# Eight-expert two-layer MLP with biases and ReLU in fp16 matmuls

A Trainium2 kernel in Tile, and a series of changes to it. Each change is traced through the code, then its result is given.

The loop runs over eleven steps: step `s` traces `first_product(s)` for `s < 8` and `second_product(s - LAG)` for `s >= 3`, so each expert's hidden activations wait three steps in one of four `hT` slots. TensorE accumulates both products in PSUM; ScalarE applies `b1` and ReLU, a matmul with `ones1` adds `b2`, and VectorE transposes `x` in 32×32 blocks. Weights, most of `x` and the results of experts 0 to 5 move through the GpSimd queue, whose DMAs are kept in program order by `ordered` and, apart from `load_w1(0)` and the two bias loads ahead of the loop, issued from the list `ring`, which is popped only from its head. Experts 0 and 1 of `x` arrive through two fp32 tiles, `x32`, that share the tag `out` with the results. Tile inserts the waits between engines and gives each tag's slots out in order of first write.

## The reference

~~~python
import numpy as np
def setup_inputs():
    n_experts, capacity, hidden, expert_hidden = 8, 256, 512, 2048
    return {
        "x": np.random.randn(n_experts, capacity, hidden).astype(np.float32),
        "w1": np.random.randn(n_experts, hidden, expert_hidden).astype(np.float32),
        "w2": np.random.randn(n_experts, expert_hidden, hidden).astype(np.float32),
        "b1": np.random.randn(n_experts, expert_hidden).astype(np.float32),
        "b2": np.random.randn(n_experts, hidden).astype(np.float32),
    }
def reference(x: np.ndarray, w1: np.ndarray, w2: np.ndarray,
              b1: np.ndarray, b2: np.ndarray) -> np.ndarray:
    h = np.matmul(x, w1) + b1[:, np.newaxis, :]
    h = np.maximum(h, 0)
    return (np.matmul(h, w2) + b2[:, np.newaxis, :]).astype(np.float32)
import numpy as _np_drawn
_drawn = setup_inputs
def setup_inputs():
    _np_drawn.random.seed(5911908)
    return _drawn()
~~~

## The kernel

This version passes the check below.

~~~python
from contextlib import ExitStack
import concourse.bass as bass
import concourse.tile as tile
from concourse import bass_utils, mybir
from concourse._compat import with_exitstack
@with_exitstack
def kernel_body(
    ctx: ExitStack,
    tc: tile.TileContext,
    x: bass.AP,
    w1: bass.AP,
    w2: bass.AP,
    b1: bass.AP,
    b2: bass.AP,
    out: bass.AP,
):
    nc = tc.nc
    fp32 = mybir.dt.float32
    fp16 = mybir.dt.float16
    E, T, H = x.shape
    M = w1.shape[2]
    P = 128
    nTB = T // P
    nKC = H // P
    nJ = M // P
    B = 32
    nB = P // B
    LAG = 3
    REUSED = {E - 2: 2, E - 1: 3}
    LATE = range(E - 2)
    PARTS = {E - 2: ((0, 25, False), (25, 121, True), (121, 128, False))}
    nXF32 = 2
    X_LOADS = {2: 2, 4: 4}
    def ordered(ins):
        return tc.keep_in_program_order(ins)
    singles = ctx.enter_context(tc.tile_pool(name="singles", bufs=1))
    w1_pool = ctx.enter_context(tc.tile_pool(name="w1", bufs=3))
    w2_pool = ctx.enter_context(tc.tile_pool(name="w2", bufs=3))
    w2t_pool = ctx.enter_context(tc.tile_pool(name="w2t", bufs=1))
    x_pool = ctx.enter_context(tc.tile_pool(name="xp", bufs=1))
    xT_pool = ctx.enter_context(tc.tile_pool(name="xTp", bufs=2))
    hT_pool = ctx.enter_context(tc.tile_pool(name="hT", bufs=LAG + 1))
    out_pool = ctx.enter_context(tc.tile_pool(name="outp", bufs=E - 2))
    psum_h = ctx.enter_context(tc.tile_pool(name="psum_h", bufs=3, space=bass.MemoryType.PSUM))
    psum_o = ctx.enter_context(tc.tile_pool(name="psum_o", bufs=2, space=bass.MemoryType.PSUM))
    ones1 = singles.tile([1, P], fp16)
    b2_sb = singles.tile([1, E * H], fp16)
    b1_rows = singles.tile([E * nB, M // nB], fp32)
    b1T = singles.tile([P, nJ * B + nB - 1], fp32)
    x16 = [None] * E
    xT = [None] * E
    w1_sb = [None] * E
    w2_sb = [None] * E
    hT = [None] * E
    results = []
    pending = {}
    def load_x(first, n):
        R = n * T // P
        t = x_pool.tile([P, R, H], fp16, tag=f"x{first}", name=f"x{first}")
        ordered(nc.gpsimd.dma_start(
            out=t, in_=x[first : first + n].rearrange("e (p r) h -> (e p) r h", r=R)
        ))
        for i in range(n):
            x16[first + i] = (t, i * (P // n), R)
    def load_w1(e):
        w1_sb[e] = w1_pool.tile([P, nKC, M], fp16, tag="w1", name="w1sb")
        ordered(nc.gpsimd.dma_start(
            out=w1_sb[e], in_=w1[e].rearrange("(p kc) m -> p kc m", kc=nKC)
        ))
    def load_w2(e):
        src = w2[e].rearrange("(p j) h -> p j h", j=nJ)
        w2_sb[e] = []
        t = w2_pool.tile([P, nJ, H], fp16, tag="w2", name="w2sb")
        ordered(nc.gpsimd.dma_start(out=t, in_=src))
        w2_sb[e].append((0, nJ, t))
    def load_w2_piece(e, lo, hi):
        t = w2t_pool.tile([P, hi - lo, H], fp16, tag=f"w2_{lo}", name=f"w2_{lo}")
        src = w2[e].rearrange("(p j) h -> p j h", j=nJ)
        ordered(nc.gpsimd.dma_start(out=t, in_=src[:, lo:hi, :]))
        if w2_sb[e] is None:
            w2_sb[e] = []
        w2_sb[e].append((lo, hi, t))
    def transposes(e):
        t, p0, R = x16[e]
        n = R // nTB
        xT[e] = xT_pool.tile([P, nKC, T], fp16, tag="xT", name="xT")
        for g in range(T // R // B):
            src = t[p0 + B * g : p0 + B * (g + 1)]
            for b in range(nB):
                block = src[:, :, b * (H // nB) : (b + 1) * (H // nB)].rearrange(
                    "p (n tb) (i kc) -> p tb kc n i", tb=nTB, kc=nKC)
                out = xT[e][b * B : (b + 1) * B].rearrange(
                    "p kc (tb g i n) -> p tb g kc n i", tb=nTB, i=B, n=n)
                if n == 1:
                    nc.vector.transpose(out=out[:, :, g, :, 0, :], in_=block[:, :, :, 0, :])
                    continue
                for tb in range(nTB):
                    nc.vector.transpose(out=out[:, tb, g], in_=block[:, tb])
    def first_product(e):
        hT[e] = hT_pool.tile([P, nJ, T], fp16, tag="hT", name="hT")
        for j in range(nJ):
            bias_at = j * B + e * nB + nB - 1
            ph = psum_h.tile([P, T], fp32, tag="ph", name="ph")
            for kc in range(nKC):
                ordered(nc.tensor.matmul(
                    out=ph,
                    lhsT=w1_sb[e][:, kc, :].rearrange("p (q j) -> p q j", j=nJ)[:, :, j],
                    rhs=xT[e][:, kc, :],
                    start=(kc == 0),
                    stop=(kc == nKC - 1),
                ))
            nc.scalar.activation(
                out=hT[e][:, j, :],
                in_=ph,
                func=mybir.ActivationFunctionType.Relu,
                bias=b1T[:, bias_at : bias_at + 1],
                scale=1.0,
            )
            if j == nJ // 2 and e + 1 < E:
                transposes(e + 1)
    def flush(e):
        dst, src = pending.pop(e)
        ordered(nc.gpsimd.dma_start(out=dst, in_=src))
    def store(e, po):
        if e in REUSED:
            out_sb = results[REUSED[e]]
        else:
            results.append(out_pool.tile([P, nTB, H], fp32, tag="out", name="out"))
            out_sb = results[e]
        nc.vector.tensor_copy(out=out_sb[:, 0, :], in_=po[0])
        nc.scalar.copy(out=out_sb[:, 1, :], in_=po[1])
        dst = out[e].rearrange("(p tb) h -> p tb h", tb=nTB)
        if e in LATE:
            pending[e] = (dst, out_sb)
            return
        for p0, p1, scalar in PARTS.get(e, ((0, P, False),)):
            (nc.scalar if scalar else nc.sync).dma_start(out=dst[p0:p1], in_=out_sb[p0:p1])
    def second_product(e):
        po = []
        for tb in range(nTB):
            t = psum_o.tile([P, H], fp32, tag=f"po{tb}", name=f"po{tb}")
            po.append(t)
            ordered(nc.tensor.matmul(
                out=t, lhsT=ones1, rhs=b2_sb[0:1, e * H : (e + 1) * H], start=True, stop=False,
            ))
        for lo, hi, t in w2_sb[e]:
            for tb in range(nTB):
                for j in range(lo, hi):
                    ordered(nc.tensor.matmul(
                        out=po[tb],
                        lhsT=hT[e][:, j, tb * P : (tb + 1) * P],
                        rhs=t[:, j - lo, :],
                        start=False,
                        stop=(j == nJ - 1),
                    ))
        store(e, po)
    x32 = []
    for e in range(nXF32):
        x32.append(out_pool.tile([P, nTB, H], fp32, tag="out", name="x32"))
        nc.sync.dma_start(out=x32[e], in_=x[e].rearrange("(p tb) h -> p tb h", tb=nTB))
    load_w1(0)
    ordered(nc.gpsimd.dma_start(
        out=b2_sb,
        in_=b2.rearrange("e h -> (e h)").rearrange("(o f) -> o f", o=1),
    ))
    ordered(nc.gpsimd.dma_start(out=b1_rows, in_=b1.rearrange("e (b i) -> (e b) i", b=nB)))
    nc.vector.memset(ones1, 1.0)
    for e in range(nXF32):
        t = x_pool.tile([P, nTB, H], fp16, tag=f"x{e}", name=f"x{e}")
        nc.vector.tensor_copy(out=t, in_=x32[e])
        x16[e] = (t, 0, nTB)
        if e == 0:
            transposes(e)
    for b in range(nB):
        nc.vector.transpose(
            out=b1T[b * B : (b + 1) * B, nB - 1 - b : nB - 1 - b + nJ * B],
            in_=b1_rows.rearrange("r (i j) -> r j i", j=nJ),
        )
    ring = []
    for s in range(1, E + LAG - 1):
        if s < E:
            if s in X_LOADS:
                ring.append((s - 2, load_x, (s, X_LOADS[s])))
            ring.append((s - 2, load_w1, (s,)))
        if s >= LAG:
            ring.append((s - 2, load_w2, (s - LAG,)))
    for lo, hi in ((0, 8), (8, 12), (12, 16)):
        ring.append((0, load_w2_piece, (E - 1, lo, hi)))
    for e in LATE:
        ring.append((e + LAG + 1, flush, (e,)))
    for s in range(E + LAG):
        while ring and ring[0][0] <= s:
            _, put, args = ring.pop(0)
            put(*args)
        if s < E:
            first_product(s)
        if s >= LAG:
            second_product(s - LAG)
    assert not ring and not pending
_INS = ['x', 'w1', 'w2', 'b1', 'b2']
_OUTS = [((8, 256, 512), 'float32')]
def kernel(**inputs):
    import numpy as _np
    import concourse.bacc as _bacc
    import concourse.tile as _tile
    from concourse import mybir as _mybir
    from concourse.bass_utils import run_bass_kernel_spmd as _run
    nc = _bacc.Bacc("TRN2", target_bir_lowering=False, num_devices=1)
    arrays, args = {}, []
    for name in _INS:
        a = _np.ascontiguousarray(inputs[name])
        if a.dtype.kind in "iu":
            a = a.astype(_np.int64)
        arrays[f"in_{name}_dram"] = a
        args.append(nc.dram_tensor(f"in_{name}_dram", a.shape, _mybir.dt.from_np(a.dtype), kind="ExternalInput").ap())
    for i, (shape, dtype) in enumerate(_OUTS):
        dt = _mybir.dt.from_np(_np.dtype(dtype))
        args.append(nc.dram_tensor(f"out_{i}_dram", shape, dt, kind="ExternalOutput").ap())
    with _tile.TileContext(nc) as tc:
        kernel_body(tc, *args)
    r = _run(nc, [arrays], core_ids=[0])
    got = tuple(r.results[0][f"out_{i}_dram"] for i in range(len(_OUTS)))
    return got[0]
~~~

## The check

Each version is built for the chip and then run in the instruction-level simulator with its race detector on. The run must end, and the outputs must be finite and agree with the reference within bounds. A version can fail by a data race (a PSUM bank conflict among them), a semaphore race, a deadlock, NaN or inf, wrong values, a read of memory that it has not written, or a refusal by the build. The simulator fills memory that was never written with NaN and refuses most reads of bytes that still belong to an earlier tile. Tile gives a tile its slot at its first write; tiles of one tag take their slots in the order in which the code first writes them, while other ready work may be reordered; a deadlock over slots is found when the kernel is built.

## Change 1, to the kernel above

This one passes the check and is taken as given; a later change starts from it.

~~~diff
--- before.py
+++ after.py
@@ -26,9 +26,8 @@
     B = 32
     nB = P // B
     LAG = 3
-    REUSED = {E - 2: 2, E - 1: 3}
     LATE = range(E - 2)
-    PARTS = {E - 2: ((0, 25, False), (25, 121, True), (121, 128, False))}
+    PARTS = {}
     nXF32 = 2
     X_LOADS = {2: 2, 4: 4}
     def ordered(ins):
@@ -36,11 +35,10 @@
     singles = ctx.enter_context(tc.tile_pool(name="singles", bufs=1))
     w1_pool = ctx.enter_context(tc.tile_pool(name="w1", bufs=3))
     w2_pool = ctx.enter_context(tc.tile_pool(name="w2", bufs=3))
-    w2t_pool = ctx.enter_context(tc.tile_pool(name="w2t", bufs=1))
     x_pool = ctx.enter_context(tc.tile_pool(name="xp", bufs=1))
     xT_pool = ctx.enter_context(tc.tile_pool(name="xTp", bufs=2))
     hT_pool = ctx.enter_context(tc.tile_pool(name="hT", bufs=LAG + 1))
-    out_pool = ctx.enter_context(tc.tile_pool(name="outp", bufs=E - 2))
+    out_pool = ctx.enter_context(tc.tile_pool(name="outp", bufs=E))
     psum_h = ctx.enter_context(tc.tile_pool(name="psum_h", bufs=3, space=bass.MemoryType.PSUM))
     psum_o = ctx.enter_context(tc.tile_pool(name="psum_o", bufs=2, space=bass.MemoryType.PSUM))
     ones1 = singles.tile([1, P], fp16)
@@ -52,7 +50,6 @@
     w1_sb = [None] * E
     w2_sb = [None] * E
     hT = [None] * E
-    results = []
     pending = {}
     def load_x(first, n):
         R = n * T // P
@@ -67,19 +64,11 @@
         ordered(nc.gpsimd.dma_start(
             out=w1_sb[e], in_=w1[e].rearrange("(p kc) m -> p kc m", kc=nKC)
         ))
-    def load_w2(e):
+    def load_w2(e, pieces=((0, nJ),)):
         src = w2[e].rearrange("(p j) h -> p j h", j=nJ)
-        w2_sb[e] = []
-        t = w2_pool.tile([P, nJ, H], fp16, tag="w2", name="w2sb")
-        ordered(nc.gpsimd.dma_start(out=t, in_=src))
-        w2_sb[e].append((0, nJ, t))
-    def load_w2_piece(e, lo, hi):
-        t = w2t_pool.tile([P, hi - lo, H], fp16, tag=f"w2_{lo}", name=f"w2_{lo}")
-        src = w2[e].rearrange("(p j) h -> p j h", j=nJ)
-        ordered(nc.gpsimd.dma_start(out=t, in_=src[:, lo:hi, :]))
-        if w2_sb[e] is None:
-            w2_sb[e] = []
-        w2_sb[e].append((lo, hi, t))
+        w2_sb[e] = w2_pool.tile([P, nJ, H], fp16, tag="w2", name="w2sb")
+        for lo, hi in pieces:
+            ordered(nc.gpsimd.dma_start(out=w2_sb[e][:, lo:hi], in_=src[:, lo:hi]))
     def transposes(e):
         t, p0, R = x16[e]
         n = R // nTB
@@ -122,11 +111,7 @@
         dst, src = pending.pop(e)
         ordered(nc.gpsimd.dma_start(out=dst, in_=src))
     def store(e, po):
-        if e in REUSED:
-            out_sb = results[REUSED[e]]
-        else:
-            results.append(out_pool.tile([P, nTB, H], fp32, tag="out", name="out"))
-            out_sb = results[e]
+        out_sb = out_pool.tile([P, nTB, H], fp32, tag="out", name="out")
         nc.vector.tensor_copy(out=out_sb[:, 0, :], in_=po[0])
         nc.scalar.copy(out=out_sb[:, 1, :], in_=po[1])
         dst = out[e].rearrange("(p tb) h -> p tb h", tb=nTB)
@@ -143,13 +128,14 @@
             ordered(nc.tensor.matmul(
                 out=t, lhsT=ones1, rhs=b2_sb[0:1, e * H : (e + 1) * H], start=True, stop=False,
             ))
-        for lo, hi, t in w2_sb[e]:
+        half = nJ // 2 if e == E - 1 else nJ
+        for lo in range(0, nJ, half):
             for tb in range(nTB):
-                for j in range(lo, hi):
+                for j in range(lo, lo + half):
                     ordered(nc.tensor.matmul(
                         out=po[tb],
                         lhsT=hT[e][:, j, tb * P : (tb + 1) * P],
-                        rhs=t[:, j - lo, :],
+                        rhs=w2_sb[e][:, j, :],
                         start=False,
                         stop=(j == nJ - 1),
                     ))
@@ -184,8 +170,7 @@
             ring.append((s - 2, load_w1, (s,)))
         if s >= LAG:
             ring.append((s - 2, load_w2, (s - LAG,)))
-    for lo, hi in ((0, 8), (8, 12), (12, 16)):
-        ring.append((0, load_w2_piece, (E - 1, lo, hi)))
+    ring.append((E + LAG - 3, load_w2, (E - 1, ((0, nJ // 2), (nJ // 2, nJ)))))
     for e in LATE:
         ring.append((e + LAG + 1, flush, (e,)))
     for s in range(E + LAG):
~~~

## Change 2, on top of change 1

This one passes the check and is taken as given; a later change starts from it.

~~~diff
--- before.py
+++ after.py
@@ -3,6 +3,7 @@
 import concourse.tile as tile
 from concourse import bass_utils, mybir
 from concourse._compat import with_exitstack
+from concourse.masks import make_identity
 @with_exitstack
 def kernel_body(
     ctx: ExitStack,
@@ -119,7 +120,11 @@
             pending[e] = (dst, out_sb)
             return
         for p0, p1, scalar in PARTS.get(e, ((0, P, False),)):
-            (nc.scalar if scalar else nc.sync).dma_start(out=dst[p0:p1], in_=out_sb[p0:p1])
+            ordered((nc.scalar if scalar else nc.sync).dma_start(out=dst[p0:p1], in_=out_sb[p0:p1]))
+        if e == E - 1:
+            marks = singles.tile([16, 16, P], fp32)
+            for m in range(1, 17):
+                ordered(nc.sync.dma_start(out=marks[:m, m - 1, : 8 * m], in_=x[0, :m, : 8 * m]))
     def second_product(e):
         po = []
         for tb in range(nTB):
~~~

## Change 3, to the kernel above

~~~diff
--- before.py
+++ after.py
@@ -40,7 +40,7 @@
     x_pool = ctx.enter_context(tc.tile_pool(name="xp", bufs=1))
     xT_pool = ctx.enter_context(tc.tile_pool(name="xTp", bufs=2))
     hT_pool = ctx.enter_context(tc.tile_pool(name="hT", bufs=LAG + 1))
-    out_pool = ctx.enter_context(tc.tile_pool(name="outp", bufs=E - 2))
+    out_pool = ctx.enter_context(tc.tile_pool(name="outp", bufs=E))
     psum_h = ctx.enter_context(tc.tile_pool(name="psum_h", bufs=3, space=bass.MemoryType.PSUM))
     psum_o = ctx.enter_context(tc.tile_pool(name="psum_o", bufs=2, space=bass.MemoryType.PSUM))
     ones1 = singles.tile([1, P], fp16)
~~~

The change raises `bufs` of `out_pool` from `E - 2` to `E` and keeps `REUSED`, `results` and `w2t_pool` as they are. Two things are to be checked: whether the per-partition sizes of all SBUF pools, with two more 4 KiB slots, sum to no more than the usable space, and whether each tile rewritten through `REUSED` has first been read by its `flush`.

Per partition, `w1` and `w2` hold three 16 KiB slots each, 96 KiB. `w2t` holds 8 + 4 + 4 KiB for its three tags, `xp` 2 + 2 + 4 + 8 KiB, `xTp` two slots of 2 KiB and `hT` four of 8 KiB. These make 164 KiB, or 167,936 bytes. `singles` adds 256 + 8,192 + 2,048 + 2,060 = 12,556 bytes, since a one-row tile still reserves its bytes on every partition.

The Trainium skill, page "SBUF — State Buffer", gives 224 KiB per partition less 16 KiB of DMA-descriptor scratch, so about 212,800 bytes. About 32,300 remain for `outp`, the last SBUF pool opened. One `out` tile is 2 × 512 fp32 values, 4,096 bytes, and `bufs=E` asks for eight: 32,768 bytes. The request exceeds the space by over 400 bytes even without padding.

For the second place, step 7 pops flushes 2 and 3, and `store(6)` and `store(7)` rewrite `results[2]` and `results[3]` in steps 9 and 10. That order is right, but the pool cannot be placed when the kernel is built.

Verdict: the build refuses it.

Result: the version was refused by the build.

~~~text
ValueError: Not enough space for pool "outp" with 32 kb per partition, max_allocated=0 in MemoryType.SB. There was 31.5625 kb per partition left
  Pool allocated at kernel.py:43
  line 220, in kernel: kernel_body(tc, *args)
~~~

## Change 4, on top of change 2

~~~diff
--- before.py
+++ after.py
@@ -3,7 +3,6 @@
 import concourse.tile as tile
 from concourse import bass_utils, mybir
 from concourse._compat import with_exitstack
-from concourse.masks import make_identity
 @with_exitstack
 def kernel_body(
     ctx: ExitStack,
@@ -39,7 +38,7 @@
     x_pool = ctx.enter_context(tc.tile_pool(name="xp", bufs=1))
     xT_pool = ctx.enter_context(tc.tile_pool(name="xTp", bufs=2))
     hT_pool = ctx.enter_context(tc.tile_pool(name="hT", bufs=LAG + 1))
-    out_pool = ctx.enter_context(tc.tile_pool(name="outp", bufs=E))
+    out_pool = ctx.enter_context(tc.tile_pool(name="outp", bufs=E - 2))
     psum_h = ctx.enter_context(tc.tile_pool(name="psum_h", bufs=3, space=bass.MemoryType.PSUM))
     psum_o = ctx.enter_context(tc.tile_pool(name="psum_o", bufs=2, space=bass.MemoryType.PSUM))
     ones1 = singles.tile([1, P], fp16)
~~~

The change removes the unused `make_identity` import and lowers `bufs` of `out_pool` from `E` to `E - 2`, while `store` still takes a new tile for every expert. Two things are to be checked: whether the `flush` calls that free slots for the last two `out_sb` tiles precede those tiles' first writes without waiting on them, and whether both `x32` tiles are released before later results need their slots.

The ring holds `load_w2` for expert 7 at step 8, followed by the flushes. Step 8 pops that load and flushes 0 to 4, and step 9 pops flush 5. `store(6)` first writes its tile in step 9, after the pops, and `store(7)` in step 10. On the GpSimd queue flush 0 stands behind the load, which needs the `w2` slot of expert 4. `second_product(4)` in step 7 releases it, and its PSUM tiles need only the copies of `store(2)`. Nothing in that chain waits for result 6 or 7, so flushes 0 and 1 can finish and free two slots.

Ten `out` tiles now share six slots. The first six written are `x32[0]`, `x32[1]` and results 0 to 3. Each `x32` tile is read by a single `nc.vector.tensor_copy(out=t, in_=x32[e])` before the step loop, and nothing that copy waits for is a result or a flush. Both slots are therefore released without any flush, and results 4 and 5, written in steps 7 and 8, take them.

No statement calls `make_identity`, so its import binds nothing that is needed.

Verdict: it passes the check.

Result: the version passed the check.

## Change 5, to the kernel above

~~~diff
--- before.py
+++ after.py
@@ -122,11 +122,7 @@
         dst, src = pending.pop(e)
         ordered(nc.gpsimd.dma_start(out=dst, in_=src))
     def store(e, po):
-        if e in REUSED:
-            out_sb = results[REUSED[e]]
-        else:
-            results.append(out_pool.tile([P, nTB, H], fp32, tag="out", name="out"))
-            out_sb = results[e]
+        out_sb = out_pool.tile([P, nTB, H], fp32, tag="out", name="out")
         nc.vector.tensor_copy(out=out_sb[:, 0, :], in_=po[0])
         nc.scalar.copy(out=out_sb[:, 1, :], in_=po[1])
         dst = out[e].rearrange("(p tb) h -> p tb h", tb=nTB)
~~~

The change makes `store` take a new `out_pool` tile for every expert instead of rewriting tiles kept in `results`, with `bufs` still `E - 2`. Two things are to be checked: whether the slots for the last two `out_sb` tiles are freed by `flush` calls issued before those tiles are first written, and whether no remaining code depends on the entries of `results` or `REUSED`.

Ten tiles now carry the tag `out`, two `x32` and eight results, in six slots. The `x32` tiles are read only by the early `tensor_copy` calls, so their slots serve results 4 and 5, and results 6 and 7 need two flushed tiles. Step 7 pops `load_w2` for expert 6, the three pieces for expert 7, then flushes 0 to 3. `store(6)` and `store(7)` follow in steps 9 and 10.

Ahead of flush 0 on the GpSimd queue, the load for expert 6 needs the `w2` slot of expert 3, released by `second_product(3)` in step 6. The pieces each have a slot of their own in `w2t_pool`. None of this waits for result 6 or 7, so flushes 0 and 1 complete and the circle never closes.

`results` and `REUSED` were read only in the branch that the diff removes. `flush` takes its tile from `pending[e] = (dst, out_sb)`, and the direct stores read the local `out_sb`, with `PARTS` covering rows 0 to 128 for expert 6. No remaining line needs an entry of either.

Verdict: it passes the check.

Result: the version passed the check.
